# A change to a kernel

A Trainium2 kernel in raw Bass. Each change is traced through the code before it is run; then its result is given, and at the end why.

## The inputs

From the reference program:

~~~python
D_MODEL = 2048
BATCH = 1
SEQ = 256
DEPTH = 2
N_MIXERS = 2
POOL_WINDOWS = (2, 4, 8, 16)
N_POOL_GROUPS = 4
POOL_GROUP_DIM = D_MODEL // N_POOL_GROUPS
ATTN_PATTERNS = ((128, 1), (512, 4), (2048, 16))
N_ATTN_GROUPS = 3
HEAD_DIM = 128
N_SLOTS = 8
GROUP_WIDTH = N_SLOTS * HEAD_DIM
QKV_WIDTH = 3 * N_ATTN_GROUPS * GROUP_WIDTH
BLOCK = 128
N_TOTAL_HEADS = N_ATTN_GROUPS * N_SLOTS
D_FF = 4 * D_MODEL
LN_EPS = 1e-5
DEEPNORM_ALPHA = (2 * DEPTH) ** 0.25
DEEPNORM_BETA = (8 * DEPTH) ** -0.25
N_POOL_LAYERS = (DEPTH + 1) // 2
N_ATTN_LAYERS = DEPTH // 2
DEPTH_2 = 1
MIX_WIDTH = D_MODEL
SSM_WIDTH = MIX_WIDTH // 2
SSM_GROUP = 16
SSM_GROUPS = SSM_WIDTH // SSM_GROUP
SSM_STATE = 64
DT_MIN = 1e-3
DT_MAX = 1e-1
QK_NOPE_DIM = 128
QK_ROPE_DIM = 64
V_HEAD_DIM = 128
MLA_WIDTH = MIX_WIDTH - SSM_WIDTH
MLA_HEADS = MLA_WIDTH // V_HEAD_DIM
Q_LORA_RANK = D_MODEL // 4
KV_LORA_RANK = D_MODEL // 8
ROPE_THETA = 10000.0
Q_BLOCK = 128
CONV_WIDTH = 3
RMS_EPS = 1e-6
def setup_inputs(seed=0):
    out = dict(first_inputs(seed))
    for name, value in second_inputs(seed + 1).items():
        if name != "x":
            out[name + "_2"] = value
    return out
def setup_inputs(seed=0):
    import zlib
    import numpy as np
    out = dict(_drawn_inputs(seed))
    spreads = {}
    factors = {'attn_norm_w_2': 3.322,
     'ssm_lambda_re_2': 200.0,
     'ssm_lambda_im_2': 32.088,
     'ssm_log_dt_2': 35.856,
     'ssm_b_re_2': 44.576,
     'ssm_b_im_2': 45.088,
     'ssm_c_re_2': 44.448,
     'ssm_c_im_2': 44.68,
     'ssm_b_glu_2': 3.357}
    for name, (base, spread) in spreads.items():
        noise = np.random.default_rng([zlib.crc32(name.encode()), seed]).standard_normal(out[name].shape)
        drawn = base * np.exp(spread * noise) if base else spread * noise
        out[name] = __import__('jax').numpy.asarray(drawn.astype(out[name].dtype))
    for name, factor in factors.items():
        out[name] = (out[name] * factor).astype(out[name].dtype)
    return out
~~~

## The kernel

This version passes the check below. Parts that the changes do not touch are left out, as marked.

~~~python
from contextlib import ExitStack
import concourse.bass as bass
from concourse import mybir
F32 = mybir.dt.float32
F32R = mybir.dt.float32r
I32 = mybir.dt.int32
ALU = mybir.AluOpType
ACT = mybir.ActivationFunctionType
AX = mybir.AxisListType
P = 128
T = 256
D = 2048
# ... lines 13 to 69 left out
LO0, _l = {}, 0
for _name, _n in (("mix0", 4), ("mlp0", 4), ("mix1", 4), ("attn2", 4), ("q", 1), ("kv", 1), ("mla", 2), ("ffn2", 4)):
    LO0[_name] = _l
# ... lines 73 to 117 left out
def build(nc, x_t, x_rows, gain_rows, weights, ssm_compact, ssm_skip, features, consts, dist_table, ssm_lam, positions, out):
    with ExitStack() as ctx:
# ... lines 120 to 209 left out
        q_tmp = at("q_tmp", 12, [P, 4, T])
        kv_tmp = at("kv_tmp", 18, [P, 2, T])
        y_mix = at("y_mix", 24, [P, 8, T])
        m_prob_buf = at("m_prob_buf", 58, [P, 384])
        m_turned_buf = at("m_turned_buf", 59.5, [P, 384])
        k_rope = at("k_rope", 61, [ROPE, T])
        rope_a = at("rope_a", 62, [ROPE, T])
        mla_out = at("mla_out", 50, [P, 8, T])
        gelu_tmp = at("gelu_tmp", 65, [P, 8, T])
        gelu_hi = at("gelu_hi", 73, [P, 8, T], F32R)
        gelu_lo = at("gelu_lo", 81, [P, 8, T], F32R)
        gate_out = at("gate_out", 32, [P, 8, T])
        ssm_tmp = at("ssm_tmp", 40, [P, 8, T])
        ssm_hi = at("ssm_hi", 65, [P, 8, T], F32R)
        ssm_lo = at("ssm_lo", 32, [P, 8, T], F32R)
        mla_tmp = at("mla_tmp", 40, [P, 8, T])
        mla_hi = at("mla_hi", 0, [P, 8, T], F32R)
        mla_lo = at("mla_lo", 8, [P, 8, T], F32R)
        ps = ctx.enter_context(nc.psum_tensor("ps", [P, 8, 512], F32))
        drive_dram = nc.dram_tensor("drive_tables", (PAIRS, P, 2 * P), F32, kind="Internal").ap()
        read_dram = nc.dram_tensor("read_tables", (PAIRS, P, 3 * P), F32, kind="Internal").ap()
        def half(bank, h):
            return ps[:, bank, h * T:(h + 1) * T]
        def block_ps(b):
            return ps[:, 2 * b:2 * b + 2, :].rearrange("p b (h t) -> p (b h) t", t=T)
        def wait_used(eng, q, s=SLOTS - 1):
            eng.wait_ge(chunk_used, q * SLOTS + (SLOTS + s + 1))
        def up_quad(q0, g, per):
            return q0 if isinstance(g, int) and g == 0 else g * per + (q0 - 1)
        def m_buf(slot, a, b):
            return m_io[:, slot % 2, a:b, :].rearrange("p a t -> p (a t)")
        def fcol(name, i):
            return feat[:, bass.ds(FEAT[name] + i, 1)]
        def ccol(name, a=0, n=None, rows=P):
            n = dict(CONSTS)[name] - a if n is None else n
            return const[0:rows, CONST[name] + a:CONST[name] + a + n]
        landed = [sem(f"landed{i}") for i in range(SLOTS)]
        hi_ready, lo_ready, chunk_used = sem("hi_ready"), sem("lo_ready"), sem("chunk_used")
        x_landed = [sem(f"x_landed{i}") for i in range(4)]
        table_landed, lam_landed, out_landed = sem("table_landed"), sem("lam_landed"), sem("out_landed")
        ones_ready = sem("ones_ready")
        x_hi_ready, x_lo_ready, resid_landed, resid_ready = sem("x_hi_ready"), sem("x_lo_ready"), sem("resid_landed"), sem("resid_ready")
        tail_done, tok_var, tok_std, tok_xc, tok_turned, tok_y, x_scaled, row_used = (
            sem(n) for n in ("tail_done", "tok_var", "tok_std", "tok_xc", "tok_turned", "tok_y", "x_scaled", "row_used"))
        rows_landed = {n: sem("rows_landed_" + n) for n in ("mix0", "mlp0", "mix1", "mlp1", "final")}
        rows_biased, rows_squared, first_rstd = sem("rows_biased"), sem("rows_squared"), sem("first_rstd")
        block_free = sem("block_free")
        down_free = sem("down_free")
        tile_summed = sem("tile_summed")
        hidden_ready, hidden_hi, hidden_lo = sem("hidden_ready"), sem("hidden_hi"), sem("hidden_lo")
        conv_start, conv_done, sig_ready = sem("conv_start"), sem("conv_done"), sem("sig_ready")
        pad_ready, summed, pooled, pooled_hi, pooled_lo = (sem(n) for n in ("pad_ready", "summed", "pooled", "pooled_hi", "pooled_lo"))
        y_hi, y_lo, powers_ready = sem("y_hi"), sem("y_lo"), sem("powers_ready")
        norm_sq, norm_var, norm_std, norm_y, norm_hi, norm_lo = (
            sem(n) for n in ("norm_sq", "norm_var", "norm_std", "norm_y", "norm_hi", "norm_lo"))
        qk_summed, v_ready = sem("qk_summed"), sem("v_ready")
        scores_done, shift_ready, exp_done, prob_ready = sem("scores_done"), sem("shift_ready"), sem("exp_done"), sem("prob_ready")
        turned, turned_copied, head_done, head_hi, head_lo = (sem(n) for n in ("turned", "turned_copied", "head_done", "head_hi", "head_lo"))
        compact_landed, skip_landed, job_ready, job_turned, job_lags, job_copied, lags_copied, inner_ready, tables_stored, inner_stored = (
            sem(n) for n in ("compact_landed", "skip_landed", "job_ready", "job_turned", "job_lags", "job_copied", "lags_copied",
                             "inner_ready", "tables_stored", "inner_stored"))
        drive_landed = [sem(f"drive_landed{i}") for i in range(3)]
        read_landed, fill_free = sem("read_landed"), sem("fill_free")
        angles_ready, trig_ready, table_ready = sem("angles_ready"), sem("trig_ready"), sem("table_ready")
        drive_done, state_copied, scan_done, scan_rest_done, y_done, y_ready = (
            sem(n) for n in ("drive_done", "state_copied", "scan_done", "scan_rest_done", "y_done", "y_ready"))
        ssm_sq, ssm_var, ssm_root, ssm_high, ssm_low, y_other = (sem(n) for n in ("ssm_sq", "ssm_var", "ssm_root", "ssm_high", "ssm_low", "y_other"))
        gelu_sq, gelu_arg, gelu_sig, gelu_ready, gelu_hi_ready, gelu_lo_ready, glu_sig, gated = (
            sem(n) for n in ("gelu_sq", "gelu_arg", "gelu_sig", "gelu_ready", "gelu_hi_ready", "gelu_lo_ready", "glu_sig", "gated"))
        m_q, m_q_copied, m_kv_copied, rope_done, rope_ready, m_score, m_shift, m_exp, m_prob, m_turned, m_pt, m_out, m_out_copied = (
            sem(n) for n in ("m_q", "m_q_copied", "m_kv_copied", "rope_done", "rope_ready", "m_score", "m_shift", "m_exp", "m_prob",
                             "m_turned", "m_pt", "m_out", "m_out_copied"))
        act_steps, dve_steps, pool_steps = sem("act_steps"), sem("dve_steps"), sem("pool_steps")
        source = {"q": [(block_free, 2 + BLOCK["proj"] + 3)], "kv": [(block_free, 2 + BLOCK["proj"] + 4)],
                  "mla": [(m_out_copied, 4 * p + 4) for p in range(2)]}
        def norm_tmp(name):
            return {"q": q_tmp, "kv": kv_tmp, "mla": mla_tmp}[name][:]
        def norm_ps(name):
            return half({"q": 0, "kv": 1, "mla": 4}[name], 0)
        def down_ps(nb):
# ... lines 290 to 296 stand in the diff
            return a[:, tt, 512 * nb:512 * nb + 512]
        block = ctx.enter_context(nc.Block())
        def scan_view(pairs):
            return state[:, :, pairs, ROUND:].rearrange("p r s (j b) -> p r s j b", b=8)
        def scan_hop(eng, step, tmp, pairs, n, prev, cur, level, m):
            a, b = (tmp[:, i, 0:2 * n * m].rearrange("p (r s b) -> p r s b", r=2, s=n) for i in range(2))
            re = hop[:, level, 0:1, pairs].unsqueeze(3).to_broadcast([P, 2, n, m])
            cross = hop[:, level, 1:3, pairs].unsqueeze(3).to_broadcast([P, 2, n, m])
            step(eng.tensor_tensor(a, prev, re, ALU.mult))
            step(eng.tensor_tensor(b, prev[:, ::-1], cross, ALU.mult))
            step.settle()
            step(eng.tensor_tensor(a, a, b, ALU.add))
            step.settle()
            step(eng.tensor_tensor(cur, cur, a, ALU.add))
            step.settle()
        def scan_steps(eng, step, tmp, first, n, j0, j1):
            pairs = slice(first, first + n)
            sv = scan_view(pairs)
            for j in range(j0, j1):
                scan_hop(eng, step, tmp, pairs, n, sv[:, :, :, j - 1], sv[:, :, :, j], 0, 8)
        def scan_levels(eng, step, tmp, first, n):
            pairs = slice(first, first + n)
            ends = scan_view(pairs)[:, :, :, ROUND - 1]
            for level in range(3):
                d = 1 << level
                scan_hop(eng, step, tmp, pairs, n, ends[:, :, :, 0:8 - d], ends[:, :, :, d:8], 1 + level, 8 - d)
        def scan_carry(eng, step, tmp, first, n):
            m, pairs = ROUND - 1, slice(first, first + n)
            sv, shape = scan_view(pairs), [P, n, m, m]
            fa, fb = (tmp[:, i, 0:n * m * m].rearrange("p (s j b) -> p s j b", j=m, b=m) for i in range(2))
            for r, (pa, pb, o) in enumerate(((pow_re, pow_im, ALU.subtract), (pow_im, pow_re, ALU.add))):
                tgt = sv[:, r, :, 0:m, 1:8]
                step(eng.tensor_tensor(fa, pa[:, pairs, 0:m].unsqueeze(3).to_broadcast(shape),
                                       sv[:, 0, :, m, 0:m].unsqueeze(2).to_broadcast(shape), ALU.mult))
                step(eng.tensor_tensor(fb, pb[:, pairs, 0:m].unsqueeze(3).to_broadcast(shape),
                                       sv[:, 1, :, m, 0:m].unsqueeze(2).to_broadcast(shape), ALU.mult))
                step.settle()
                step(eng.tensor_tensor(tgt, tgt, fa, ALU.add))
                step.settle()
                step(eng.tensor_tensor(tgt, tgt, fb, o))
                step.settle()
        def scan_shift(eng, step, first, n):
            pairs = slice(first, first + n)
            step(eng.memset(state[:, :, pairs, 0:1], 0.0))
            step(eng.tensor_copy(state[:, :, pairs, 1:8], state[:, :, pairs, 8 * ROUND:8 * ROUND + 7]))
            step.settle()
        def times(eng, step, tmp, re, nim, re0, nim0, f_re, f_im, f_nim):
            for out_, fa, fb in ((re, f_re, f_im), (nim, f_nim, f_re)):
                step(eng.tensor_tensor(out_, re0, fa, ALU.mult))
                step(eng.tensor_tensor(tmp, nim0, fb, ALU.mult))
                step.settle()
                step(eng.tensor_tensor(out_, out_, tmp, ALU.add))
                step.settle()
        def copy_y(op, hf, n, rest):
            a, k = n // 4, n % 4
            banks, tiles = (slice(4, 6), slice(0, 4)) if hf == 0 else (slice(6, 7), slice(4, 6)) if rest else (slice(7, 8), slice(6, 8))
            src = ps[32 * k:32 * k + 32, banks, :].rearrange("p n (c a x) -> p (n c) a x", c=2, a=4)[:, :, a].rearrange(
                "p c (j b) -> p c j b", j=ROUND)
            dst = y_mix[32 * a:32 * a + 32, tiles, :].rearrange("p c (b j k) -> p c k j b", j=ROUND, k=STEP)[:, :, k]
            return op(dst, src, *rest)
        @block.sync
        def _(sp):
            def load(q, s, width=CW):
                sp.wait_ge(lo_ready, q * SLOTS + (s + 1))
                sp.dma_start(raw[:, s, 0:width],
                             weights[bass.ds(q * SLOTS + s, 1), :, 0:width].rearrange("a p c -> p (a c)")).then_inc(landed[s], 16)
            xv = x_t.rearrange("(n p) t -> p n t", p=P)
            for p in range(4):
                sp.dma_start(x_in[:, 4 * p:4 * p + 4, :], xv[:, 4 * p:4 * p + 4, :]).then_inc(x_landed[p], 16)
            def load_quads(q0, q1, widths=(CW,) * 4):
                with sp.Fori(q0, q1) as q:
                    for s in range(SLOTS):
                        load(q, s, widths[s])
            def load_attn(i0, i1):
                for i in range(i0, i1):
                    for s in range(SLOTS):
                        load(QUAD["attn"] + i, s, ATTN_WIDTHS[i % 3][s])
            def load_row(name):
                sp.dma_start(row[name][:], gain_rows[ROWS[name]].partition_broadcast(P)).then_inc(rows_landed[name[:-2]], 16)
            load_quads(0, QUAD["mlp0"] + 2)
# ... lines 377 to 406 left out
            sp.wait_ge(norm_lo, LO0["attn2"] + 4)
# ... lines 408 to 420 left out
            sp.wait_ge(norm_lo, LO0["ffn2"] + 4)
# ... lines 422 to 431 left out
        def _(act):
# ... lines 433 to 446 left out
            def norm_squares(name, src):
                act.wait_ge(norm_lo, LO0[name])
# ... lines 449 to 453 left out
            def norm_root(name):
                k = NORM[name]
                act.wait_ge(norm_lo, LO0[name])
# ... lines 457 to 469 left out
            def x_piece(name, y, p):
                n = 4 * TURNED[name] + p + 1
                gain, g0, bias, b0 = GAIN[name]
                if LO0[name] + p >= 2:
                    act.wait_ge(norm_lo, LO0[name] + max(0, p - 1))
# ... lines 475 to 874 left out
        def _(dve):
# ... lines 876 to 887 left out
            def norm(name, gain, src, dst_hi, dst_lo):
# ... lines 889 to 895 left out
                def lo(p):
                    dve.wait_ge(norm_hi, LO0[name] + p + 1)
                    a = slice(p * w, p * w + w)
                    dve.tensor_tensor(dst_lo[:, a, :], y[:, a, :], dst_hi[:, a, :].bitcast(F32), ALU.subtract).then_inc(norm_lo, 1)
# ... lines 900 to 945 left out
            def x_low(name, y, p):
                dve.wait_ge(norm_hi, LO0[name] + p + 1)
                a = slice(4 * p, 4 * p + 4)
                dve.tensor_tensor(xlo[:, a, :], y[:, p % 2], xhi[:, a, :].bitcast(F32), ALU.subtract).then_inc(norm_lo, 1)
# ... lines 950 to 1305 left out
            def rope(n, dst):
# ... lines 1307 to 1311 left out
                dve.tensor_tensor(dst, dst, rope_a[:], ALU.add).then_inc(rope_ready, 1)
            def rope_head(h):
                rope(h + 1, m_buf(h, 4, 5)[0:ROPE, :])
            def softmax_in(h):
                dve.wait_ge(m_score, h + 1)
                step(dve.tensor_tensor(m_prob_buf[:, 0:384], ps[:, 2, 0:384], ccol("causal"), ALU.add))
                step.settle()
                step(dve.tensor_reduce(m_max[:, 0:1], m_prob_buf[:, 0:128], AX.X, ALU.max))
                step(dve.tensor_reduce(m_max[:, 1:2], m_prob_buf[:, 128:384], AX.X, ALU.max))
                step.settle()
                dve.tensor_scalar(m_max[:], m_max[:], -MLA_SCALE, None, ALU.mult).then_inc(m_shift, 1)
            def softmax_out(h):
                dve.wait_ge(m_exp, h + 1)
                step(dve.reciprocal(m_den[:], m_den[:]))
                step.settle()
                dve.tensor_scalar(m_prob_buf[:, 0:128], m_prob_buf[:, 0:128], m_den[:, 0:1], None, ALU.mult)
                dve.tensor_scalar(m_prob_buf[:, 128:384], m_prob_buf[:, 128:384], m_den[:, 1:2], None, ALU.mult).then_inc(m_prob, 1)
            def gelu_in(hf):
                k = 2.0 * (2.0 / 3.141592653589793) ** 0.5
                t = gelu_tmp[:, 4 * hf:4 * hf + 4, :]
                dve.wait_ge(gelu_sq, hf + 1)
                step(dve.tensor_scalar(t, t, 0.044715 * k, k, ALU.mult, ALU.add))
                step.settle()
                dve.tensor_tensor(t, t, y_mix[:, 4 * hf:4 * hf + 4, :], ALU.mult).then_inc(gelu_arg, 1)
            def gelu_out(hf):
                u = y_mix[:, 4 * hf:4 * hf + 4, :]
                dve.wait_ge(gelu_sig, hf + 1)
                dve.tensor_tensor(u, u, gelu_tmp[:, 4 * hf:4 * hf + 4, :], ALU.mult).then_inc(gelu_ready, 1)
            def gelu_low(hf):
                u = y_mix[:, 4 * hf:4 * hf + 4, :]
                dve.wait_ge(gelu_hi_ready, hf + 1)
                dve.tensor_tensor(gelu_lo[:, 4 * hf:4 * hf + 4, :], u, gelu_hi[:, 4 * hf:4 * hf + 4, :].bitcast(F32),
                                  ALU.subtract).then_inc(gelu_lo_ready, 1)
            def gate_y(i):
                a = slice(2 * i, 2 * i + 2)
                dve.wait_ge(glu_sig, i + 1)
                dve.sem_inc(fill_free, 1)
                dve.tensor_tensor(y_mix[:, a, :], y_mix[:, a, :], gate_out[:, a, :], ALU.mult).then_inc(gated, 1)
            def gated_low(i):
                dve.wait_ge(ssm_high, i + 1)
                for k in range(2 * i, 2 * i + 2):
                    ins = dve.scalar_tensor_tensor(out=ssm_lo[:, k, :], in0=y_mix[:, k, :], scalar=fcol("ssm_out_norm_w_2", k),
                                                   in1=ssm_hi[:, k, :].bitcast(F32), op0=ALU.mult, op1=ALU.subtract)
                ins.then_inc(ssm_low, 1)
            def ssm_scale():
                dve.wait_ge(ssm_root, 1)
                step(dve.reciprocal(ssm_rstd[:], ssm_std[:]))
                step.settle()
            def add_ssm(nb):
                wait_used(dve, *PLACE["out_ssm", 2 * nb + 1])
                for tt in range(2):
                    r = row_block(resid, tt, nb)
                    ins = dve.scalar_tensor_tensor(out=r, in0=ps[:, fill_bank("out_ssm", nb) + tt, :], scalar=ssm_rstd[:, tt:tt + 1], in1=r,
                                                   op0=ALU.mult, op1=ALU.add)
                ins.then_inc(fill_free, 1)
            lo_mixer(4, 8)
            lo_mixer(8, 10)
            dve.wait_ge(powers_ready, 1)
            dve.wait_ge(state_copied, 3)
            steps_of(0, 1, 4)
            lo_mixer(10, 11)
            steps_of(0, 4, 7)
            lo_mixer(11, 12)
            steps_of(0, 7, 8)
            scan_levels(dve, step, scan_tmp, 0, SCAN_DVE)
            lo_mixer(12, 13)
            close_scan(0)
            lo_mixer(13, 14)
            dve.wait_ge(state_copied, 7)
            steps_of(1, 1, 3)
            lo_mixer(14, 15)
            steps_of(1, 3, 6)
            lo_mixer(15, 16)
            steps_of(1, 6, 8)
            lo_mixer(16, 17)
            scan_levels(dve, step, scan_tmp, 16, SCAN_DVE)
            close_scan(1)
            lo_mixer(17, 19)
            norm("q", "mla_q_norm_w_2", mix_in[:, 0:4, :], cq_hi, cq_lo)
            norm("kv", "mla_kv_norm_w_2", mix_in[:, 4:6, :], ckv_hi, ckv_lo)
            dve.wait_ge(trig_ready, 4)
            rope(0, k_rope[:])
            dve.wait_ge(y_done, 2)
# ... lines 1395 to 1400 stand in the diff
            rope_head(1)
            softmax_out(0)
            gelu_in(1)
            for hf in range(2):
                gelu_out(hf)
            for hf in range(2):
                gelu_low(hf)
            lo_mixer(19, 20)
            for h in range(1, N_HEADS):
                softmax_in(h)
                if h < N_HEADS - 1:
                    rope_head(h + 1)
                softmax_out(h)
                if 2 <= h <= 5:
                    gate_y(h - 2)
                lo_mixer(2 * h + 18, 2 * h + 20)
                if 2 <= h <= 5:
                    gated_low(h - 2)
                if h == 6:
                    ssm_scale()
                    add_ssm(0)
            lo_mixer(34, 35)
            add_ssm(1)
            norm("mla", "mla_out_norm_w_2", mla_out, mla_hi, mla_lo)
            for nb in range(2, 4):
                lo_mixer(31 + 2 * nb, 33 + 2 * nb)
                add_ssm(nb)
            for nb in range(2):
                lo_mixer(39 + 2 * nb, 41 + 2 * nb)
                wait_used(dve, *PLACE["out_mla", 2 * nb + 1])
                n = FILL["out_mla", nb] + 1
                add_block(nb, fill_bank("out_mla", nb), fill_free, 1, n)
            last = [(nb, (b, b + 1), PLACE["out_mla", 2 * nb + 1], TAIL["out_mla"] + nb - 1)
                    for nb, b in ((2, fill_bank("out_mla", 2)), (3, fill_bank("out_mla", 3)))]
            tail("ffn2", last, fill_free, FILL["out_mla", 2], y_rms, QUAD["ffn"], lo_at=1, none=True)
            q0, h0, n = QUAD["ffn"], HIDDEN["ffn"], FF2 // HID
            def conv_rest(g, half_):
                dve.wait_ge(conv_start, g * 2 + (half_ + 1))
                for lag, tap in ((1, 1), (2, 0)):
                    for nt in range(4):
                        i = g * 4 + (half_ * (FF2 // P) + nt)
                        o = conv[:, 4 * half_ + nt, lag:T]
                        ins = dve.scalar_tensor_tensor(out=o, in0=up_sum[:, half_, nt, 0:T - lag],
                                                       scalar=fcol("ffn_conv_w_2", i + tap * (2 * FF2 // P)), in1=o,
                                                       op0=ALU.mult, op1=ALU.add)
                        if lag == 1:
                            step(ins)
                    if lag == 1:
                        step.settle()
                ins.then_inc(conv_done, 1)
                dve.wait_ge(conv_done, g * 2 + (half_ + 1))
            def group(g, q, q_up, adds, last=False):
                gate_sum, value_sum = up_sum[:, 0], up_sum[:, 1]
                conv_rest(g, 0)
                sum_tile(value_sum, q_up, 0, 0)
                lo1(q, 0)
                dve.wait_ge(sig_ready, g + 1)
                if not (isinstance(g, int) and g == 0):
                    dve.wait_ge(hidden_lo, g + h0)
                step(dve.tensor_tensor(hid[:], conv[:, 0:4, :], gate_sig[:], ALU.mult))
                for s in range(1, SLOTS):
                    sum_tile(value_sum, q_up, s, s)
                    lo1(q, s)
                conv_rest(g, 1)
                def value():
                    step.settle()
                    dve.tensor_tensor(hid[:], hid[:], conv[:, 4:8, :], ALU.mult).then_inc(hidden_ready, 1)
                def split(hi, lo):
                    dve.wait_ge(hidden_hi, g + (h0 + 1))
                    dve.tensor_tensor(lo[:], hid[:], hi[:].bitcast(F32), ALU.subtract).then_inc(hidden_lo, 1)
                if last:
                    value()
                for s in range(SLOTS):
                    if adds:
                        add_down(q, s)
                    else:
                        sum_tile(gate_sum, q, s, s)
                    lo1(q + 1, s)
                    if s == 0:
                        split(end_hi, end_lo) if last else value()
# ... lines 1481 to 1608 left out
        def _(pe):
# ... lines 1610 to 1648 left out
            def wide_first(name, q, free):
                pe.wait_ge(block_free, free)
                banks = FIRST_BANKS[name]
                for p in range(4):
                    ks = range(4 * p, 4 * p + 4)
                    pe.wait_ge(norm_hi, LO0[name] + p + 1)
# ... lines 1655 to 1661 left out
                    pe.wait_ge(norm_lo, LO0[name] + p + 1)
# ... lines 1663 to 1712 left out
            def block_first(name, q, free):
                pe.wait_ge(block_free, free)
                b = TURNED_IN[name][0]
                for p in range(4):
                    ks = range(4 * p, 4 * p + 4)
                    pe.wait_ge(norm_hi, LO0[name] + p + 1)
# ... lines 1719 to 1725 left out
                    pe.wait_ge(norm_lo, LO0[name] + p + 1)
# ... lines 1727 to 1827 left out
            def v_part(h, j):
                q = QUAD["attn"] + 3 * h
                if h == 0:
                    pe.wait_ge(norm_hi, LO0["mlp0"] + j + 1)
# ... lines 1832 to 1842 left out
                if h == 0:
                    pe.wait_ge(norm_lo, LO0["mlp0"] + j + 1)
# ... lines 1845 to 1963 left out
                    pe.wait_ge(block_free, n0 + i // 4 + 1)
                q, s = PLACE["proj", i]
                quad_tile(q, i // 4 % 2, i % 4, s, 1)
            block_first("attn2", QUAD["mixer"], n0 + 1)
            for i in range(4, 6):
                proj_tile(i)
            drive(0)
            drive(1)
            for i in range(6, 10):
                proj_tile(i)
            drive(2)
            drive(3)
            for i in range(10, 13):
                proj_tile(i)
            read_out(0)
            for i in range(13, 15):
                proj_tile(i)
            norm("q", mix_in)
            norm("kv", mix_in)
            rope(mix_in[:, 6, :], 3)
            read_out(1)
            def project_q(h):
                q, s = PLACE["mla", h]
                chunk(q, s)
                for j in range(2):
                    ins = tile(half(0, j), s, j * ROPE, 192, 4, cq_hi, cq_lo)
                ins.then_inc(m_q, 1)
            def project_kv(h):
                s = PLACE["mla", h][1]
                tile(half(1, 0), s, 768, 256, 2, ckv_hi, ckv_lo)
                for tt in range(2):
                    o = ps[:, 1, T + tt * HD:T + (tt + 1) * HD]
                    for k in range(2):
                        c, t = slice(768 + k * 256 + P, 768 + k * 256 + 256), slice(tt * P, tt * P + P)
                        pe.matmul(o, ckv_hi[:, k, t], whi[:, s, c], start=k == 0, stop=False)
                        pe.matmul(o, ckv_hi[:, k, t], wlo[:, s, c], start=False, stop=False)
                        ins = pe.matmul(o, ckv_lo[:, k, t], whi[:, s, c], start=False, stop=k == 1)
                ins.then_inc(chunk_used, 1)
            def rope_q(h):
                pe.wait_ge(m_q_copied, h + 1)
                rope(m_buf(h, 1, 2))
            def mla_scores(h):
                pe.wait_ge(m_kv_copied, h + 1)
                pe.wait_ge(rope_ready, h + 2)
                q, k, turned_q = m_buf(h, 0, 1), m_buf(h, 2, 3), m_buf(h, 4, 5)
                for qt in range(2):
                    o = ps[:, 2, 128 * qt:128 + 256 * qt]
                    t, keys = slice(qt * P, qt * P + P), slice(0, P + P * qt)
                    pe.matmul(o, q[:, t], k[:, keys], start=True, stop=False)
                    ins = pe.matmul(o, turned_q[0:ROPE, t], k_rope[:, keys], start=False, stop=True)
                ins.then_inc(m_score, 1)
            def mla_turn(h):
                pe.wait_ge(m_prob, h + 1)
                for b in range(3):
                    ins = pe.transpose(ps[:, 3, b * P:(b + 1) * P], m_prob_buf[:, b * P:(b + 1) * P], ccol("ident"))
                ins.then_inc(m_turned, 1)
            def mla_mix(h):
                pe.wait_ge(m_pt, h + 1)
                pt, v = m_turned_buf, m_buf(h, 3, 4)
                pe.matmul(ps[:, 4, 0:128], v[:, 0:HD], pt[:, 0:128], start=True, stop=True)
                pe.matmul(ps[:, 4, 128:256], v[:, 0:HD], pt[:, 128:256], start=True, stop=False)
                pe.matmul(ps[:, 4, 128:256], v[:, HD:2 * HD], pt[:, 256:384], start=False, stop=True).then_inc(m_out, 1)
            def fill_glu(i, j):
                n = FILL["glu", i]
                q, s = PLACE["glu", i]
                if j == 0:
                    if i == 0:
                        pe.wait_ge(y_ready, 2)
                        pe.wait_ge(y_other, 1)
                    if n >= 2:
                        pe.wait_ge(fill_free, n - 1)
                    chunk(q, s)
                ins = tile(half(6 + n % 2, j), s, j * P, 256, 8, gelu_hi, gelu_lo, (gelu_lo_ready, 0) if i + j == 0 else None)
                if j:
                    ins.then_inc(chunk_used, 1)
            def out_rows_tile(kind, i, tt):
                hi, lo = (ssm_hi, ssm_lo) if kind == "out_ssm" else (mla_hi, mla_lo)
                k0 = 4 * (i % 2)
                return rows_tile(ps[:, fill_bank(kind, i // 2) + tt, :], PLACE[kind, i][1], tt, range(k0, k0 + 4), hi, lo, i % 2 == 0, i % 2 == 1)
            def out_ready(kind, i):
# ... lines 2044 to 2050 stand in the diff
                    pe.wait_ge(norm_lo, LO0["mla"] + i + 1)
            def out_fill(kind, i, tt):
                if tt == 0:
                    out_ready(kind, i)
                ins = out_rows_tile(kind, i, tt)
                if tt:
                    ins.then_inc(chunk_used, 1)
            def fill(h, part):
                if 1 <= h <= 4:
                    fill_glu(h - 1, part)
                elif h >= 5:
                    out_fill("out_ssm", h - 5, part)
            def ssm_squares():
                pe.wait_ge(ssm_sq, 4)
                pe.wait_ge(rope_ready, N_HEADS + 1)
                for tt in range(2):
# ... lines 2067 to 2075 stand in the diff
            project_q(1)
            for h in range(N_HEADS):
                mla_scores(h)
                if h < N_HEADS - 1:
                    rope_q(h + 1)
                    project_kv(h + 1)
                if h < N_HEADS - 2:
                    project_q(h + 2)
                    mla_turn(h)
                    fill(h, 0)
                    mla_mix(h)
                    fill(h, 1)
                elif h == N_HEADS - 2:
                    fill(h, 0)
                    ssm_squares()
                    mla_turn(h)
                    fill(h, 1)
                    mla_mix(h)
                else:
                    fill(h, 0)
                    fill(h, 1)
                    mla_turn(h)
                    out_fill("out_ssm", 3, 0)
                    mla_mix(h)
            out_fill("out_ssm", 3, 1)
            out_fill("out_ssm", 4, 0)
            out_fill("out_ssm", 4, 1)
            norm("mla", mla_out)
            for i in range(5, 8):
                for tt in range(2):
                    out_fill("out_ssm", i, tt)
            for i in range(4):
                for tt in range(2):
                    out_fill("out_mla", i, tt)
            for tt in range(2):
                for i in range(4, 8):
                    if tt == 0:
                        out_ready("out_mla", i)
                    ins = out_rows_tile("out_mla", i, tt)
                    if tt:
                        ins.then_inc(chunk_used, 2 if i == 7 else 1)
                    elif i % 2:
                        ins.then_inc(tail_done, 1)
            turn_x("ffn2", xn, fill_free, FILL["out_mla", 2] + 4, 1)
            q0, b0, h0, n = QUAD["ffn"], BLOCK["ffn"], HIDDEN["ffn"], FF2 // HID
            w0 = WIDE["ffn"]
            def up(g, quad):
                for i in range(2):
                    wide_block(quad + i, g * 8 + (w0 + 4 * i - 3))
            wide_first("ffn2", q0, b0 + 1)
            wide_block(q0 + 1, w0 + 1)
            with pe.Fori(0, n - 1) as g:
                up(g + 1, g * 3 + (q0 + 2))
                down(g * 3 + (q0 + 4), g * 8 + UNITS["ffn"], g + (h0 + 1))
            down_last(q0 + 3 * n - 1, UNITS["ffn"] + 8 * (n - 1), h0 + n, end_hi, end_lo)
def shape_constants():
    import numpy as np
    t = np.zeros((P, N_CONST), np.float32)
    def put(name, a):
        t[:a.shape[0], CONST[name]:CONST[name] + a.shape[1]] = a
    put("ident", np.eye(P))
    far = 1e37
    dist = np.zeros((P, 3 * 384), np.float32)
    lag = np.arange(T)[:, None] - np.arange(T)[None, :]
    for g, (window, dil) in enumerate(((128, 1), (512, 4), (2048, 16))):
        ok = (lag >= 0) & (lag <= window) & (lag % dil == 0)
        d = np.where(ok, lag, far)
        dist[:, 384 * g:384 * g + 128] = d[:P, :P]
        dist[:, 384 * g + 128:384 * g + 384] = d[P:, :]
    c = np.where(lag >= 0, 0.0, -far)
    put("causal", np.concatenate([c[:P, :P], c[P:, :]], axis=1))
    n = N_GROUPS * N_HEADS
    put("slope", np.broadcast_to(-np.exp2(-8.0 * np.arange(1, n + 1) / n) / ATTN_SCALE, (P, n)))
    sel, rot, h = np.zeros((P, ROPE)), np.zeros((P, ROPE)), ROPE // 2
    for i in range(ROPE):
        sel[ROPE + i, i] = 1.0
    for i in range(h):
        rot[ROPE + h + i, i] = -1.0
        rot[ROPE + i, h + i] = 1.0
    put("sel", sel)
# ... lines 2156 to 2247 left out
~~~

## The check

Each version is built for the chip and then run in the instruction-level simulator with its race detector on. The run must end, and the outputs must be finite and agree with the reference within bounds. A version can fail by a data race, a semaphore race, a deadlock, NaN or inf, wrong values, a read of memory that it has not written, or a refusal by the build. The simulator fills memory that was never written with NaN and refuses most reads of bytes that still belong to an earlier tile.

## Change 1, to the kernel above

~~~diff
--- before.py
+++ after.py
@@ -290,7 +290,7 @@
             return ps[:, 4 + 2 * (nb % 2):6 + 2 * (nb % 2), :]
         def fill_bank(kind, nb):
             n = FILL[kind, nb]
-            return 2 if n >= 6 and n % 2 == 0 else 6
+            return 0 if n == 5 else 2 if n >= 6 and n % 2 == 0 else 6
         def rows_of(a, nb):
             return a[:, :, 512 * nb:512 * nb + 512]
         def row_block(a, tt, nb):
@@ -1395,6 +1395,7 @@
             for n in range(16):
                 ins = copy_y(dve.tensor_copy, 1, n, ())
             ins.then_inc(y_other, 1)
+            dve.wait_ge(rope_ready, 1)
             rope_head(0)
             gelu_in(0)
             softmax_in(0)
@@ -2044,7 +2045,7 @@
                 n = FILL[kind, i // 2]
                 chunk(*PLACE[kind, i])
                 if i % 2 == 0:
-                    pe.wait_ge(fill_free, n if n < 6 else n - 1)
+                    pe.wait_ge(fill_free, n if n < 5 else n - 1)
                 if i < 2 and kind == "out_ssm":
                     pe.wait_ge(ssm_low, 2 * i + 2)
                 elif i < 2:
@@ -2067,9 +2068,9 @@
                     for k in range(8):
                         ins = pe.matmul(ps[:, 5, tt:tt + 1], ssm_tmp[:, k, tt * P:tt * P + P], ones[:, 0:1], start=k == 0, stop=k == 7)
                 ins.then_inc(ssm_var, 1)
+            pe.wait_ge(norm_lo, LO0["q"] + 1)
+            project_q(0)
             pe.wait_ge(norm_lo, LO0["kv"] + 1)
-            pe.wait_ge(rope_ready, 1)
-            project_q(0)
             project_kv(0)
             pe.wait_ge(y_ready, 1)
             rope_q(0)
~~~

### Trace

1. Hunks in order.
- `fill_bank`: fill number n == 5 moves from PSUM banks 6,7 to banks 0,1.
- DVE: `dve.wait_ge(rope_ready, 1)` is added before `rope_head(0)`.
- `out_ready`: for n == 5 the `fill_free` threshold drops from 5 to 4.
- PE: `project_q(0)` (bank 0) moves ahead of the `LO0["kv"] + 1` wait, behind a new `norm_lo >= LO0["q"] + 1`; `pe.wait_ge(rope_ready, 1)` is removed.

2. Which fill is n == 5? `FILL` is defined in lines left out, so it is rebuilt from the increments. `gate_y(i)` raises `fill_free` four times (values 1 to 4), `add_ssm(0..3)` gives 5 to 8. `fill_glu` uses `half(6 + n % 2, j)`, n = 0..3. Then out_ssm nb = 0..3 is n = 4..7. Test: n = 4 waits 4 (last glu read), old n = 5 waits 5 (`add_ssm(0)` freed 6,7), n = 6 uses banks 2,3 and waits 5, n = 7 uses 6,7 and waits 6. The counts agree with the printed formulas, so n == 5 is out_ssm chunks i = 2, 3.

3. When are banks 0,1 written by that fill? `fill(7, 0)` is `out_fill("out_ssm", 2, 0)`, issued after `mla_scores(7)`. Do earlier readers of banks 0,1 finish first? The last `project_q(7)` runs at h = 5; `rope_q(7)` at h = 6 waits `m_q_copied >= 8`, so the bank 0 copy is complete. `project_kv(7)` runs at h = 6; `mla_scores(7)` waits `m_kv_copied >= 8`, covering bank 1. Both waits precede the fill on PE. Closed by those two lines.

4. Accumulation flags: i = 2 starts, i = 3 stops, tt = 0 in bank 0, tt = 1 in bank 1. Between them PE writes bank 3 (`mla_turn`), bank 4 (`mla_mix`); `norm_ps("mla")` is bank 4. No other start lands in banks 0,1. The reader `add_ssm(1)` takes the same `fill_bank` and waits `wait_used` on chunk 3. Writer and reader agree.

5. Does n = 7 still find banks 6,7 free? Their last user is now n = 4, read by `add_ssm(0)` (value 5); n = 7 waits 6. Safe. The lower threshold 4 for n = 5 is already met by n = 4's wait, so no cycle arises.

6. Later users of banks 0,1: `turn_x("ffn2", xn, fill_free, FILL["out_mla", 2] + 4, 1)`, which DVE's `tail("ffn2", ...)` feeds, through `tok_xc`, only after `add_ssm(1)`. The body of `turn_x` is left out; the argument is printed.

7. New wait `norm_lo >= LO0["q"] + 1`. From the table: LO0 q = 16, kv = 17, so the waits are 17 and 18. Value 17 comes from `lo(0)` of the q norm on DVE and covers `cq_lo`, and through `norm_hi` also `cq_hi`. Increments come from DVE alone. Is bank 0 free? `norm_ps("q")` is `half(0, 0)`; the root is read before the normed output exists, so value 17 follows that read. `project_kv(0)` keeps value 18 for bank 1.

8. Can the earlier `project_q(0)` deadlock? It calls `chunk(q, s)` for head 0's weights. DVE runs `lo_mixer(17, 19)` before `norm("q")`, and `lo_mixer(19, 20)` only after head 0's softmax, so head 0's chunk is prepared before the q norm. No new dependence on later DVE work.

9. The removed `rope_ready >= 1`. What did it order on PE? PE issues `rope(mix_in[:, 6, :], 3)` into PSUM, DVE reads it in `rope(0, k_rope[:])` and raises `rope_ready` to 1. The next PE rope is `rope_q(0)`, which calls `rope(m_buf(h, 1, 2))` without the second argument. The first call passes 3; bank 3 is next written by `mla_turn(0)`, behind `mla_scores(0)` with `rope_ready >= 2`. `ssm_squares` waits `rope_ready >= N_HEADS + 1` before writing bank 5, which marks bank 5 as the default rope bank. So the key rope and `rope_q(0)` use different banks, on that reading; the PE `rope` body is left out.

10. Independent of that reading, `rope_q(0)` stands behind `y_ready >= 1` and `m_q_copied >= 1`, neither of which passes through DVE's `rope(0)` in printed lines. The separation rests on the bank argument of step 9. `project_q(0)` and `project_kv(0)` touch banks 0,1 only. `k_rope` is read first in `mla_scores(0)`, behind `rope_ready >= 2`.

11. The added DVE wait. `rope(0)` ends reading `rope_a`; `rope_head(0)` rewrites `rope_a`. Earlier the order came through PE's removed wait. The new `dve.wait_ge(rope_ready, 1)` restores it directly, and value 1 is raised by DVE's own earlier instruction, so it is always met and by one increment only.

12. Does the copy of q into `m_io` now come too early? ACT's copy lines are left out. The removed wait covered DVE's `rope(0)` and what preceded it, including the kv norm that reads `mix_in` and `kv_tmp`. Whether `m_io` overlays those bytes cannot be formed from printed lines; no printed line shows an overlap.

13. Weighing. No printed line yields a certain fault. The riskiest new access is the n = 5 fill into banks 0,1, closed by `m_q_copied >= 8` and `m_kv_copied >= 8`. The remaining doubt is a data race from the earlier `project_q(0)` and its copy, in unseen lines. The forecast is a pass.

Verdict before the run: it passes the check (chance of passing: 72 in 100).

### Result

The version passed the check.

## Why change 1 passed

A near version failed with a data race:

~~~text
RaceCondition: Single-core race (core 0)
WRITE(rope_a_111) without proper synchronization with prior op READ(rope_a_111) which is DVE instruction #1218, but this WRITE is only synchronized with DVE instructions through #1217.
Prior Instruction I-4088 : DVE TensorTensor wait:S[dve_steps]>=314 out=[dt.float32@k_rope_110_set:[[256, 64], [1, 256]]] in=[dt.float32@k_rope_110_set:[[256, 64], [1, 256]], dt.float32@rope_a_111_set:[[256, 64], [1, 256]]] op=AluOpType.add  update:S[rope_ready]++1
[cut]
~~~

From that version to this one:

~~~diff
--- before.py
+++ after.py
@@ -1396,4 +1396,5 @@
                 ins = copy_y(dve.tensor_copy, 1, n, ())
             ins.then_inc(y_other, 1)
+            dve.wait_ge(rope_ready, 1)
             rope_head(0)
             gelu_in(0)
~~~

The change could most easily have broken at `rope_a`. In `rope(0, k_rope[:])` the last DVE instruction, `dve.tensor_tensor(dst, dst, rope_a[:], ALU.add).then_inc(rope_ready, 1)`, reads it, and the message reports a later write of it; `rope_head(0)` calls the same `rope` on DVE, whose earlier lines are left out.

In the earlier passing kernel `pe.wait_ge(rope_ready, 1)` stood ahead of `project_q(0)` and `rope_q(0)`. It likely reached the second write through a wait in the left-out body of DVE's `rope`. This change removes that PE wait, and the added `dve.wait_ge(rope_ready, 1)` takes over: only that reading instruction can raise the count to 1.

The near version lacks just this line. Its message names the prior read: I-4088, inputs `k_rope_110` and `rope_a_111`, update `rope_ready`++1, DVE instruction #1218, with the write synchronized only through #1217. The writer's line is cut; it is likely the one in `rope_head(0)`.

The deciding rule is the race detector's, read from the message and the added line: a write over bytes that an earlier DVE instruction read needs a wait or an explicit drain covering that read; queue order on DVE does not count. The Trainium skill, "VectorE: DVE Perf Modes", measures stale data for same-engine read-after-write, and notes that one intervening DVE op removed it. It does not measure write-after-read, and sixteen `copy_y` copies stand between here. The effect on a chip is not run.

The trace in hindsight. Step 11 decided it: it named the `rope_a` read and rewrite, the lost order through PE, and the wait that restores it.

Several steps rested on left-out lines: step 2 rebuilt `FILL`, steps 6 and 8 relied on the unseen `turn_x` and `lo_mixer`, step 9 inferred bank 5 as the default rope bank and step 10 rested on that, and step 11 assumed the rewrite inside `rope`. Step 6 covered `turn_x` but did not name the later fills; by `fill_bank`, every later fill starts at bank 2 or 6.

The pass settles, for the simulator, step 12's doubt over `m_io` and step 10's bank separation. Step 13 ranked the banks 0,1 fill riskiest; the near run failed at `rope_a`.

To carry over. When a cross-engine wait is removed or moved, list every buffer reuse that it ordered transitively, including scratch tiles such as `rope_a` that one engine reads and then rewrites, and check that a remaining wait covers the last reader.
